# A change to a kernel

A Trainium2 kernel in raw Bass. Each change is traced through the code before it is run; then its result is given, and at the end why.

## The inputs

From the reference program:

~~~python
D_MODEL = 1024
BATCH = 1
SEQ = 256
DEPTH = 2
N_HEADS = 16
HEAD_DIM = D_MODEL // N_HEADS
NSA_KV_HEADS = 4
NSA_GROUP = N_HEADS // NSA_KV_HEADS
CMP_BLOCK = 32
CMP_STRIDE = 16
CMP_HIDDEN = 256
SEL_BLOCK = 64
SEL_TOPK = 16
WINDOW = 512
NSA_QBLOCK = 64
FOX_QBLOCK = 128
D_FF = int(round(8 * D_MODEL / 3 / 256)) * 256
N_BUCKETS = 32
MAX_DISTANCE = 128
N_A_LAYERS = DEPTH // 2
N_B_LAYERS = DEPTH - N_A_LAYERS
HD = N_HEADS * HEAD_DIM
KVD = NSA_KV_HEADS * HEAD_DIM
NSA_IN = HD + 6 * KVD + 3 * N_HEADS
EPS = 1e-6
NEG_INF = -1e30
SEL_FORCE = 1e4
kernel_name = 'yoco_nsa_fox_macaron_trunk'
_drawn_inputs = setup_inputs
def setup_inputs(seed: int = 0) -> dict:
    key = jax.random.key(seed)
    ks = jax.random.split(key, 17)
    nrm = jax.random.normal
    f32 = jnp.float32
    x = nrm(ks[0], (BATCH, SEQ, D_MODEL), f32)
    norm_g = 1.0 + 0.05 * nrm(ks[1], (DEPTH, 3, D_MODEL), f32)
    ffn_w_in = nrm(ks[2], (DEPTH, 2, D_MODEL, 2 * D_FF), f32) * D_MODEL ** -0.5
    ffn_w_out = nrm(ks[3], (DEPTH, 2, D_FF, D_MODEL), f32) * D_FF ** -0.5
    nsa_w_in = nrm(ks[4], (N_A_LAYERS, D_MODEL, NSA_IN), f32) * D_MODEL ** -0.5
    nsa_cmp_pos = 0.5 * nrm(ks[5], (N_A_LAYERS, 2, CMP_BLOCK, HEAD_DIM), f32)
    nsa_cmp_w1 = nrm(ks[6], (N_A_LAYERS, 2, CMP_BLOCK * HEAD_DIM, CMP_HIDDEN), f32) * (CMP_BLOCK * HEAD_DIM) ** -0.5
    nsa_cmp_w2 = nrm(ks[7], (N_A_LAYERS, 2, CMP_HIDDEN, HEAD_DIM), f32) * CMP_HIDDEN ** -0.5
    nsa_w_out = nrm(ks[8], (N_A_LAYERS, HD, D_MODEL), f32) * HD ** -0.5
    rel_bias = 0.5 * nrm(ks[9], (N_BUCKETS, N_HEADS), f32)
    kv_norm_g = 1.0 + 0.05 * nrm(ks[10], (D_MODEL,), f32)
    fox_w_kvf = jnp.concatenate([nrm(ks[11], (D_MODEL, 2 * HD), f32) * D_MODEL ** -0.5,
                                 0.1 * nrm(ks[12], (D_MODEL, N_HEADS), f32) * D_MODEL ** -0.5], axis=1)
    fox_b_f = 4.0 + 0.5 * nrm(ks[13], (N_HEADS,), f32)
    fox_w_q = nrm(ks[14], (N_B_LAYERS, D_MODEL, HD), f32) * D_MODEL ** -0.5
    fox_w_out = nrm(ks[15], (N_B_LAYERS, HD, D_MODEL), f32) * HD ** -0.5
    final_g = 1.0 + 0.05 * nrm(ks[16], (D_MODEL,), f32)
    return {'x': x, 'norm_g': norm_g, 'ffn_w_in': ffn_w_in, 'ffn_w_out': ffn_w_out,
            'nsa_w_in': nsa_w_in, 'nsa_cmp_pos': nsa_cmp_pos, 'nsa_cmp_w1': nsa_cmp_w1,
            'nsa_cmp_w2': nsa_cmp_w2, 'nsa_w_out': nsa_w_out, 'rel_bias': rel_bias,
            'kv_norm_g': kv_norm_g, 'fox_w_kvf': fox_w_kvf, 'fox_b_f': fox_b_f,
            'fox_w_q': fox_w_q, 'fox_w_out': fox_w_out, 'final_g': final_g}
def setup_inputs(seed=0):
    import zlib
    import numpy as np
    out = dict(_drawn_inputs(seed))
    spreads = {}
    factors = {'kv_norm_g': 4.158}
    for name, (base, spread) in spreads.items():
        noise = np.random.default_rng([zlib.crc32(name.encode()), seed]).standard_normal(out[name].shape)
        drawn = base * np.exp(spread * noise) if base else spread * noise
        out[name] = __import__('jax').numpy.asarray(drawn.astype(out[name].dtype))
    for name, factor in factors.items():
        out[name] = (out[name] * factor).astype(out[name].dtype)
    return out
~~~

## The kernel

This version passes the check below. Parts that the changes do not touch are left out, as marked.

~~~python
import math
from contextlib import ExitStack
import numpy as np
import concourse.bass as bass
from concourse import mybir
F32 = mybir.dt.float32
F32R = mybir.dt.float32r
ALU = mybir.AluOpType
ACT = mybir.ActivationFunctionType
AX = mybir.AxisListType
P = 128
SEQ, D = 256, 1024
NT = SEQ // P
KT = D // P
H, DH = 16, 64
G = 4
KVD = G * DH
DFF = 2816
FC = 256
NJ = DFF // FC
CMP_BLOCK, CMP_STRIDE, CMP_HIDDEN = 32, 16, 256
NCMP = (SEQ - CMP_BLOCK) // CMP_STRIDE + 1
GN = G * NCMP
HN = 8 * NCMP
NB, MAXD = 32, 128
NG = 3 * H
EPS = 1e-6
NEG = -1e30
SCALE = DH ** -0.5
VP = 2 * DH + 1
OS = DH + 2
# ... lines 32 to 38 stand in the diff
    for kind in KINDS:
        rows = [] if j == 0 else pending[:1] if kind == "n" else pending
        pending = pending[len(rows):] + ([j] if kind == "n" else [j, j + 1])
        found.append((kind, j, rows))
        j += 1 if kind == "n" else 2
    return found, pending
SEGMENTS, LAST_ROWS = segments()
STAGES = {j: i for i, (kind, j, rows) in enumerate(SEGMENTS)}
PAIRS = [j for kind, j, rows in SEGMENTS if kind == "s"]
def ffn_order():
    order = []
    for kind, j, rows in SEGMENTS:
        if kind == "n":
            order += [("a", j), ("b", j)] + [("o", r) for r in rows]
        else:
            order += [("M1", j), ("M5", j), ("o", rows[0]), ("M2", j), ("M6", j)]
            order += [("o", r) for r in rows[1:]] + [("M3", j), ("M7", j), ("M4", j)]
    return order + [("o", r) for r in LAST_ROWS]
ORDER = ffn_order()
UNIT_OF = {name: i for i, name in enumerate(ORDER)}
def hidden_blocks():
    where = {}
    for kind, j, rows in SEGMENTS:
        where[j] = 0 if kind == "s" or not rows else where[rows[0]]
        if kind == "s":
            where[j + 1] = 2
    return where
BLOCK_OF = hidden_blocks()
def turns_before(j):
    return sum(1 if kind == "n" else 2 for kind, i, rows in SEGMENTS if i < j)
NTURNS = turns_before(NJ)
NSEG = len(SEGMENTS)
FFN_UNITS = len(ORDER)
U_FFN0 = 0
U_NSA = U_FFN0 + FFN_UNITS
U_CMP = [U_NSA + 6, U_NSA + 10]
U_NSAQ = [U_NSA + 8, U_NSA + 12]
U_NSA_OUT = U_NSA + 14
U_FFN1 = U_NSA_OUT + 4
U_KV = U_FFN1 + FFN_UNITS
U_FFN2 = U_KV + 8
U_FOXQ = U_FFN2 + FFN_UNITS
U_FOX_OUT = U_FOXQ + 4
U_FFN3 = U_FOX_OUT + 4
U_END = U_FFN3 + FFN_UNITS
U_FFN = [U_FFN0, U_FFN1, U_FFN2, U_FFN3]
# ... lines 85 to 96 stand in the diff
    return loads
LOADS = ring_loads()
SPLITS = ["S1", "S2", "S4", "S3"]
TURNS = ["ffn0", "nsa", "ffn1", "kv", "ffn2", "fox", "ffn3"]
GAIN = {"ffn0": 0, "nsa": 1, "ffn1": 2, "ffn2": 3, "fox": 4, "ffn3": 5, "kv": 6}
NORMS = ["ffn0", "nsa", "ffn1", "kv", "fox", "ffn3", "final"]
ADDS = ["ffn0", "nsa", "ffn1", "ffn2", "fox", "ffn3"]
TILE0 = ["nsa", "kv", "fox"]
ADD_BEFORE = {"nsa": "ffn0", "ffn1": "nsa", "kv": "ffn1", "fox": "ffn2", "ffn3": "fox", "final": "ffn3"}
def added(name, t, half):
    before = ADD_BEFORE[name]
    return 4 * ADDS.index(before) + (2 * t + half if before.startswith("ffn") else 2 * half + t) + 1
CMP_PIECES = [(0, 0), (1, 0), (0, 1), (1, 1)]
def bucket_starts():
    dist = np.arange(SEQ)
    exact = NB // 2
    scaled = np.log(np.maximum(dist, 1).astype(np.float32) / np.float32(exact)).astype(np.float32)
    scaled = scaled / np.float32(math.log(MAXD / exact))
    large = np.minimum(exact + (scaled * np.float32(NB - exact)).astype(np.int32), NB - 1)
    bucket = np.where(dist < exact, dist, large)
    return [int(np.argmax(bucket == b)) for b in range(NB)] + [SEQ]
def yoco_trunk(nc, x, norm_g, ffn_w_in, ffn_w_out, nsa_w_in, nsa_cmp_pos, nsa_cmp_w1, nsa_cmp_w2,
               nsa_w_out, rel_bias, kv_norm_g, fox_w_kvf, fox_b_f, fox_w_q, fox_w_out, final_g, out):
    ctx = ExitStack()
    with ctx:
# ... lines 122 to 127 left out
        raw = [sb(f"raw{s}", [P, UNIT]) for s in range(RING)]
        whi = [sb(f"whi{s}", [P, UNIT], F32R) for s in range(RING)]
        wlo = [sb(f"wlo{s}", [P, UNIT], F32R) for s in range(RING)]
# ... lines 131 to 139 left out
        kT = sb("kT", [P, 8, SEQ])
# ... lines 141 to 145 left out
        low = sb("low", [P, 2048])
# ... lines 147 to 188 left out
        vblk = low[0:HN, 0:1024].rearrange("p (e h d) -> p e h d", e=2, h=8)
        pcT = low[0:HN, 1024:1536].rearrange("p (c n) -> p c n", c=4)
        biasc = low[:, 1536:1536 + NT * H * NCMP].rearrange("p (t h n) -> p t h n", t=NT, h=H)
        decay0 = low[:, :].rearrange("p (h n) -> p h n", h=H)
        pc = sa[:, :, :].rearrange("p t n -> p (t n)")[:, 0:NT * H * NCMP]
        pc4 = pc.rearrange("p (t h n) -> p t h n", t=NT, h=H)
        ctmp = low[:, 1536:2048].rearrange("p (h d) -> p h d", h=8)
        win_hi = fhi[:, 0:16 * GN]
        win_lo = flo[:, 0:16 * GN]
        gateT = gg[0:NG, 0, :]
        otmp = gg[:, :, :].rearrange("p b (t h d) -> p b t h d", t=2, h=2)
        gwhi, gwlo = bhi[:, 0, :], blo[:, 0, :]
        hidden_hi = fhi[:, :].rearrange("p (k n) -> p k n", k=4)
        hidden_lo = flo[:, :].rearrange("p (k n) -> p k n", k=4)
        b11, b12, b21, b22 = nat[:, 0:UNIT], nat[:, UNIT:2 * UNIT], xn[:, :, :].rearrange("p t n -> p (t n)"), work[:, 0:UNIT]
        qT = nat[:, 0:UNIT].rearrange("p (k n) -> p k n", n=SEQ)
        u3, c22 = work[:, UNIT:UNIT + CW], work[:, UNIT + CW:UNIT + 2 * CW]
        rstd_row = work[:, UNIT:UNIT + SEQ]
        sa_p = sa[:, :, :].rearrange("p t n -> p (t n)")
        c12 = gg[:, :, :].rearrange("p t n -> p (t n)")
        def quarter(m, a):
            i, j = int(a[1]) - 1, int(a[2]) - 1
            return m[:, 4 * j:4 * j + 4, i * P:(i + 1) * P]
        def four(m):
            return m.rearrange("p (k n) -> p k n", k=4)
        def token_block(name):
            if name in SPLITS:
                i = SPLITS.index(name)
                return four(bhi[:, i, :]), four(blo[:, i, :])
# ... lines 218 to 223 stand in the diff
        def of_ffn(u):
            for f, b in enumerate(U_FFN):
                if b <= u < b + FFN_UNITS:
                    return f, b, ORDER[u - b]
            return None, 0, ("", 0)
        def unit_source(u):
# ... lines 230 to 236 stand in the diff
        rfl = rows[:, 0:SEQ]
        raux = rows[:, SEQ:2 * SEQ]
        finalb = vx[:, 0:D]
        squares_out = work[:, D:2 * D]
        fexp = work[0:H, 0:SEQ]
        flog = work[0:H, SEQ:2 * SEQ]
        fcor = work[0:H, 2 * SEQ:3 * SEQ]
        frec = work[0:H, 3 * SEQ:4 * SEQ]
        acc = [ps(f"acc{i}") for i in range(4)]
        inb = [ps(f"inb{i}") for i in range(2)]
        tb = [ps(f"tb{i}") for i in range(2)]
        tbanks = [tb[0], tb[1], acc[2], acc[3]]
        s_raw = [sem(f"raw_loaded{s}") for s in range(RING)]
        s_first = sem("first_half_loaded")
        s_hi = sem("unit_hi")
        s_hi_part = sem("unit_hi_part")
        s_lo = sem("unit_lo")
        s_used = sem("unit_used")
        s_x = [sem(f"x_loaded{t}") for t in range(NT)]
        s_small = [sem(f"small_loaded{i}") for i in range(4)]
        s_small2 = sem("small_loaded_later")
        s_const = sem("consts")
        s_setup_t = sem("setup_turned")
        s_setup = sem("setup_copied")
# ... lines 261 to 276 left out
        s_tw = sem("weights_combined")
# ... lines 278 to 281 left out
        s_alo = sem("token_block_lo")
# ... lines 283 to 338 left out
        s_cadd = sem("cmp_added")
        s_oadd = sem("o_added")
        s_fa = sem("fl_abs_ready")
        s_fexp = sem("fl_exp_act")
        s_flog = sem("fl_log")
        s_neg = sem("neg_c_ready")
        s_cst = sem("neg_c_stored")
        s_cb = sem("neg_c_loaded")
        s_ct = sem("c_turned")
        s_cq = sem("c_by_query")
        s_decay = sem("decay_ready")
        s_fg = sem("final_gain")
        s_fin = sem("final_squares")
        s_rfin = sem("final_rstd")
        s_y = sem("y_ready")
        s_ya = sem("y_ready_act")
        s_out = sem("out_stored")
        s_step = sem("dve_step")
        s_pstep = sem("pool_step")
        s_ones = sem("value_ones")
        scratch_b = nc.dram_tensor("bias_rows_dram", [16, H, 512], F32).ap()
        scratch_c = nc.dram_tensor("neg_c_dram", [H, SEQ], F32).ap()
        block = ctx.enter_context(nc.Block())
        @block.sync
# ... lines 363 to 371 stand in the diff
                    sp.dma_start(dst, src).then_inc(s_raw[slot], 16)
            def ffn_in(f, j, half, u):
                w = ffn_w_in[f // 2, f % 2][half * 512:(half + 1) * 512, :]
                w = w.rearrange("(k p) n -> p k n", p=P)
                r = raw[LOADS[u][0]][:, :].rearrange("p (k n) -> p k n", k=4)
                return [(r[:, :, 0:FC], w[:, :, j * FC:(j + 1) * FC]),
                        (r[:, :, FC:2 * FC], w[:, :, j * FC + DFF:(j + 1) * FC + DFF])]
            def ffn_out(f, j, u):
                w = ffn_w_out[f // 2, f % 2]
                r = raw[LOADS[u][0]][:, :].rearrange("p (k n) -> p k n", k=2)
                return [(r[:, k, :], w[j * FC + k * P:j * FC + (k + 1) * P, :]) for k in range(2)]
            def pair_in(f, j, i, n, to, arrived):
                c0 = j * FC + n * DFF
                w = ffn_w_in[f // 2, f % 2][i * 512:(i + 1) * 512, c0:c0 + CW].rearrange("(k p) n -> p k n", p=P)
                r = to.rearrange("p (k n) -> p k n", k=4)
                for k in (0, 2):
                    sp.dma_start(r[:, k:k + 2], w[:, k:k + 2]).then_inc(arrived, 16)
            def pair_weights(f, n, i):
                b, j = U_FFN[f], PAIRS[n]
                if i == 0 and n == 0:
                    if f == 0:
                        sp.wait_ge(s_setup_t, 2)
                    if f in (1, 2):
                        sp.wait_ge(s_rt, 8 * f)
                    sp.wait_ge(s_sumsq, NT * NORMS.index("kv" if f == 2 else f"ffn{f}") + NT)
                elif i == 0:
                    u = b + UNIT_OF["M7", PAIRS[n - 1]]
                    sp.wait_ge(s_tw, 4 * (len(PAIRS) * f + n))
                    sp.wait_ge(s_lo, u + 1)
                if i == 0:
                    pair_in(f, j, 0, 0, b11, s_b11)
                elif i == 1:
                    pair_in(f, j, 0, 1, b12, s_b12)
                elif i == 2:
                    pair_in(f, j, 1, 1, b22, s_b22)
                else:
                    pair_in(f, j, 1, 0, b21, s_b21)
            def ffn(f):
                b, n, i = U_FFN[f], 0, None
                for u, (kind, j) in enumerate(ORDER, b):
                    if u == 0:
                        (ra, wa), (rb, wb) = ffn_in(0, 0, 0, 0)
                        for k, arrived in ((0, s_first), (2, s_raw[0])):
                            for r, w in ((ra, wa), (rb, wb)):
                                sp.dma_start(r[:, k:k + 2], w[:, k:k + 2]).then_inc(arrived, 16)
                        sp.dma_start(xs[:, 1, :], x[0, P:2 * P, :]).then_inc(s_x[1], 16)
                    elif kind in "ab":
                        load(u, ffn_in(f, j, "ab".index(kind), u))
                    elif kind == "o":
                        load(u, ffn_out(f, j, u))
                    if n < len(PAIRS) and (kind, j) == (("o", 0) if n == 0 else ("b", PAIRS[n - 1] + 2)):
                        i = 0
                    if i is not None and kind in "abo":
                        for i in range(i, i + LOADS_AT_ONCE):
                            pair_weights(f, n, i)
                        i += 1
                        if i == 4:
                            n, i = n + 1, None
            def matrix(w, b, chunks):
                for c, col in enumerate(chunks):
# ... lines 432 to 438 stand in the diff
            matrix(nsa_w_in[0], U_NSA, [D, D + 2 * KVD, D + 4 * KVD])
            for xk in range(2):
# ... lines 441 to 447 stand in the diff
            ffn(1)
            matrix(fox_w_kvf, U_KV, [0, CW, 2 * CW, 3 * CW])
            ffn(2)
            matrix(fox_w_q[0], U_FOXQ, [0, CW])
            matrix(fox_w_out[0], U_FOX_OUT, [0, CW])
            ffn(3)
            for t in range(NT):
                for n, done in enumerate([s_y, s_ya]):
                    cols = slice(n * CW, (n + 1) * CW)
                    sp.wait_ge(done, t + 1)
                    sp.dma_start(out[0, t * P:(t + 1) * P, cols], xn[:, t, cols]).then_inc(s_out, 16)
            sp.wait_ge(s_out, 16 * 2 * NT)
        @block.tensor
        def _(pe):
            def turn(name, t):
                for e in range(2):
                    if name == "ffn0":
                        pe.wait_ge(s_x[t], 16)
                    elif name != "ffn2":
                        pe.wait_ge(s_xadd, added(name, t, e))
                    for k in range(4):
                        mm = pe.transpose(tbanks[2 * t + e][:, k * P:(k + 1) * P],
                                          xs[:, t, (4 * e + k) * P:(4 * e + k + 1) * P], ident[:, :])
                    mm.then_inc(s_tt, 1)
# ... lines 472 to 475 left out
            def rows_of(slot, half, t, k, o):
                tok = slice(t * P, (t + 1) * P)
                kk = 4 * half + k
                return three(o, thi[:, kk, tok], tlo[:, kk, tok], whi[slot][:, k * CW:(k + 1) * CW],
                             wlo[slot][:, k * CW:(k + 1) * CW], kk == 0, kk == KT - 1)
            def rows4(slot, half, t, o, wait_third=None):
                for k in range(4):
                    if k == 2 and wait_third:
                        pe.wait_ge(*wait_third)
                    mm = rows_of(slot, half, t, k, o)
                return mm
            def unit_in(slot, half, banks, need):
                pe.wait_ge(s_lo, need)
                for t in range(NT):
                    mm = rows4(slot, half, t, banks[t][:, :])
                mm.then_inc(s_used, 1)
            def unit(b, c, half, banks):
                u = b + 2 * c + half
                unit_in(u % RING, half, banks, u + 1)
            def first_chunk_of_all(banks):
# ... lines 496 to 500 left out
                pe.wait_ge(s_lo, 1)
# ... lines 502 to 505 left out
                pe.wait_ge(s_lo, 2)
# ... lines 507 to 509 left out
            def first_chunk(b, banks, name, banks_free=None):
                for t in range(NT):
                    for half in range(2):
                        u = b + half
                        pe.wait_ge(s_tlo, 4 * TURNS.index(name) + 2 * t + half + 1)
                        pe.wait_ge(s_lo, u + 1)
                        if half == 0 and banks_free:
                            pe.wait_ge(*banks_free[t])
                        mm = rows4(u % RING, half, t, banks[t][:, :])
# ... lines 519 to 524 left out
            def last_chunk(b, banks, following, banks_free=None):
                for t in range(NT):
                    for half in range(2):
                        u = b + half
                        pe.wait_ge(s_lo, u + 1)
                        mm = rows4(u % RING, half, t, banks[t][:, :])
# ... lines 531 to 538 left out
            def rstd_rows(name):
                pe.wait_ge(s_rstd, NORMS.index(name) + 1)
# ... lines 541 to 544 left out
            def out_columns(u, j, t, n, k, first=False, last=False):
# ... lines 546 to 548 left out
                return three(acc[2 * t + n][:, :], hidden_hi[:, kh, tok], hidden_lo[:, kh, tok],
                             whi[u % RING][:, col], wlo[u % RING][:, col], first, last)
            def out_rows(f, j):
                u = U_FFN[f] + UNIT_OF["o", j]
                pe.wait_ge(s_lo, u + 1)
# ... lines 554 to 559 left out
            def out_last(u, j, t):
                for n in range(2):
                    out_columns(u, j, t, n, 0)
                    mm = out_columns(u, j, t, n, 1, last=True)
                    mm.then_inc(s_used if (t, n) == (1, 1) else s_out_bank, 1)
            def product(f, j, name, a, bank, start, stop):
                u = U_FFN[f] + UNIT_OF[name, j]
                a_hi, a_lo = token_block(a)
                pe.wait_ge(s_lo, u + 1)
                for k in range(4):
                    col = slice(k * CW, (k + 1) * CW)
                    mm = three(bank[:, :], a_hi[:, k], a_lo[:, k], whi[u % RING][:, col], wlo[u % RING][:, col],
# ... lines 572 to 591 left out
            def ffn_chunk(f, j, rows):
                b, i = U_FFN[f], STAGES[j]
                kind, before, _ = SEGMENTS[i - 1]
                pairs = len(PAIRS) * f + sum(p < j for p in PAIRS)
                u = b + UNIT_OF["a", j]
                pe.wait_ge(s_lo, u + 1)
                if kind == "s":
                    pe.wait_ge(s_u3, pairs)
                rows4(u % RING, 0, 0, inb[0][:, :])
                if kind == "s":
                    pe.wait_ge(s_c21, pairs)
                rows4(u % RING, 0, 1, inb[1][:, :]).then_inc(s_used, 1)
# ... lines 604 to 608 left out
                unit_in((u + 1) % RING, 1, inb, u + 2)
# ... lines 610 to 612 left out
            def ffn_pair(f, j, rows):
                n = len(PAIRS) * f + PAIRS.index(j) + 1
                product(f, j, "M1", "A11", inb[1], True, False)
                if j == PAIRS[0]:
                    pe.wait_ge(s_alo, 4 * f + 1)
# ... lines 618 to 621 left out
                if j == PAIRS[0]:
                    pe.wait_ge(s_alo, 4 * f + 2)
# ... lines 624 to 626 left out
                if j == PAIRS[0]:
                    pe.wait_ge(s_alo, 4 * f + 3)
                pe.wait_ge(s_m5, n)
                product(f, j, "M3", "S4", tb[1], False, True)
                if j == PAIRS[0]:
                    pe.wait_ge(s_alo, 4 * f + 4)
# ... lines 633 to 636 left out
                product(f, j, "M4", "A22", inb[1], True, True)
            def ffn(f, following=None):
                b = U_FFN[f]
# ... lines 640 to 644 left out
                for kind, j, rows in SEGMENTS[1:]:
# ... lines 646 to 649 left out
                j, last = LAST_ROWS
                u = b + FFN_UNITS - 2
                pe.wait_ge(s_lo, u + 1)
# ... lines 653 to 655 left out
                pe.wait_ge(s_lo, u + 2)
                pe.wait_ge(s_glo, NTURNS * f + NTURNS)
                out_last(u + 1, last, 0)
# ... lines 659 to 665 left out
                out_last(u + 1, last, 1)
# ... lines 667 to 672 left out
            def round_(r, parts):
# ... lines 674 to 676 left out
                for k, src in enumerate(parts):
# ... lines 678 to 686 left out
            def scores(n, kidx, p):
                if n % 16 >= 2:
                    pe.wait_ge(s_nmax, n - 1)
                for t in (1, 0):
                    keys = (t + 1) * P
                    c0 = 0 if t else SEQ
                    for h in range(2):
                        rows = slice(h * DH, (h + 1) * DH)
                        mm = pe.matmul(acc[2 * (n % 2) + h][:, c0:c0 + keys], qT[rows, p, t * P:(t + 1) * P],
                                       kT[rows, kidx, 0:keys], start=True, stop=True)
                mm.then_inc(s_qk, 1)
            def turn_probs(n, n_first):
# ... lines 699 to 701 left out
                for h in range(2):
                    parts = [h * P, 2 * P + h * SEQ, 2 * P + h * SEQ + P]
                    for i, c in enumerate(parts):
# ... lines 705 to 745 left out
            def project_first(b, first):
                pe.wait_ge(s_lo, b + 1)
                pe.wait_ge(s_olo, first + 2)
                rows4(b % RING, 0, 0, acc[0][:, :])
            def project_out(b, first, following):
                rows4(b % RING, 0, 1, acc[1][:, :]).then_inc(s_used, 1)
                turn_o(3, first)
                pe.wait_ge(s_lo, b + 2)
                pe.wait_ge(s_olo, first + 3)
                rows4((b + 1) % RING, 1, 0, acc[0][:, :], (s_olo, first + 4))
                rows4((b + 1) % RING, 1, 1, acc[1][:, :]).then_inc(s_used, 1)
# ... lines 757 to 792 left out
            def compress(xk, i):
                u = U_CMP[xk] + i
                pe.wait_ge(s_lo, u + 1)
                for k in range(8):
# ... lines 797 to 799 left out
                    mm = three(acc[xk][0:GN, 0:CMP_HIDDEN], win_hi[:, win], win_lo[:, win],
                               whi[u % RING][:, col], wlo[u % RING][:, col], c == 0, c == 15)
# ... lines 802 to 951 left out
        def _(act):
            def hi(u):
# ... lines 954 to 956 left out
                if u in LOADS:
                    act.wait_ge(s_raw[LOADS[u][0]], 32 * LOADS[u][1])
                elif kind in ("M1", "M2", "M3"):
                    arrived = {"M1": s_b11, "M2": s_b21, "M3": s_b22}[kind]
                    act.wait_ge(arrived, 32 * (len(PAIRS) * f + PAIRS.index(j) + 1))
                else:
                    done = ["M5", "M7", "M6", "M4"].index(kind) + 1
                    act.wait_ge(s_tw, 4 * (len(PAIRS) * f + PAIRS.index(j)) + done)
                if u >= RING:
                    act.wait_ge(s_used, u - RING + 1)
                act.copy(whi[u % RING][:, :], unit_source(u)).then_inc(s_hi, 1)
            def hi_quarter(u, i):
                slot, count, last = LOADS[u]
                if i == 0:
                    act.wait_ge(s_raw[slot], 32 * count)
                    act.wait_ge(s_used, u - RING + 1)
                c = slice(i * CW, (i + 1) * CW)
                act.copy(whi[u % RING][:, c], raw[slot][:, c]).then_inc(s_hi if i == 3 else s_hi_part, 1)
# ... lines 975 to 981 left out
            def rms(name):
                act.wait_ge(s_sumsq, NT * NORMS.index(name) + NT)
                act.activation(ss[:, NT:2 * NT], ss[:, 0:NT], ACT.Sqrt, bias=epst[:, :],
                               scale=1.0 / D).then_inc(s_rms, 1)
            def normed(name):
                act.wait_ge(s_rstd, NORMS.index(name) + 1)
            def turned_half(name, t, e):
                tok = slice(t * P, (t + 1) * P)
                bank = tbanks[2 * t + e]
                act.wait_ge(s_tt, 4 * TURNS.index(name) + 2 * t + e + 1)
# ... lines 992 to 1014 left out
                act.wait_ge(s_gt, NTURNS * f + turns_before(j) + 1)
                k = BLOCK_OF[j]
                act.copy(hidden_hi[:, k:k + 2, :].rearrange("p k n -> p (k n)"), tb[0][:, :]).then_inc(s_ghi, 1)
            def pair_hidden_hi(f, j, t):
                act.wait_ge(s_gt, NTURNS * f + turns_before(j) + t + 1)
                act.copy(hidden_hi[:, :, t * P:(t + 1) * P], four(tb[0][:, :])).then_inc(s_ghi, 1)
            def tokens_hi(f, name):
                act.wait_ge(s_as, 4 * f + ["S1", "S3", "S2", "S4"].index(name) + 1)
                act.copy(token_block(name)[0], whole_block(f, name)).then_inc(s_ahi, 1)
            def ffn_chunk(f, j, rows):
                b, i = U_FFN[f], STAGES[j]
                kind, before, _ = SEGMENTS[i - 1]
                a = b + UNIT_OF["a", j]
                if kind == "s":
                    pair_hidden_hi(f, before, 1)
                elif before == 0:
                    chunk_hidden_hi(f, 0)
                    act.wait_ge(s_rrow, f + 1)
                    act.copy(rstd_row, tb[1][:, 0:SEQ]).then_inc(s_rc, 1)
                hi(a + 3)
                act.wait_ge(s_g, 2 * (NSEG * f + i))
                act.wait_ge(s_used, a + 2)
                for t in range(NT):
                    silu_tile(t)
                hi(a + 4)
# ... lines 1040 to 1046 stand in the diff
                        hi(u + 3)
            def ffn_pair(f, j, rows):
                b, i = U_FFN[f], STAGES[j]
                m = {name: b + UNIT_OF[name, j] for name in ("M1", "M5", "M2", "M6", "M3", "M7", "M4")}
                act.wait_ge(s_used, m["M1"] + 1)
                if j == PAIRS[0]:
                    act.wait_ge(s_an, 2 * f + 2)
                act.mul(u3, inb[1][:, :], rstd[:, 0:1]).then_inc(s_m1, 1)
                hi(m["M1"] + 3)
                act.wait_ge(s_used, m["M5"] + 1)
                if j == PAIRS[0]:
                    act.wait_ge(s_as, 4 * f + 3)
                    act.wait_ge(s_alo, 4 * f + 1)
                act.copy(c22, tb[1][:, :]).then_inc(s_m5, 1)
                hi(m["M5"] + 3)
                hi(m["M5"] + 4)
                act.wait_ge(s_used, m["M2"] + 1)
                act.wait_ge(s_g, 2 * (NSEG * f + i))
                act.activation(sa_p, inb[1][:, :], ACT.Silu, scale=rstd[:, 0:1]).then_inc(s_silu, 1)
                hi(m["M2"] + 3)
                hi(m["M6"] + 3)
                for r in rows[1:]:
                    hi(m["M6"] + 4)
                hi(m["M3"] + 3)
                hi(m["M7"] + 3)
                pair_hidden_hi(f, j, 0)
                act.wait_ge(s_c21, len(PAIRS) * f + PAIRS.index(j) + 1)
                act.wait_ge(s_g, 2 * (NSEG * f + i) + 1)
                act.activation(sa_p, u3, ACT.Silu).then_inc(s_silu, 1)
                hi(m["M4"] + 3)
            def ffn(f):
                b = U_FFN[f]
# ... lines 1079 to 1085 left out
                for kind, j, rows in SEGMENTS[1:]:
# ... lines 1087 to 1090 left out
                hi(b + FFN_UNITS)
# ... lines 1092 to 1124 left out
            for i, (dst, src) in enumerate([
# ... lines 1126 to 1135 left out
            for k in range(2):
                act.copy(whi[0][:, k * CW:(k + 1) * CW], raw[0][:, k * CW:(k + 1) * CW]).then_inc(s_half0, 1)
            act.wait_ge(s_raw[0], 32)
            act.copy(whi[0][:, UNIT // 2:UNIT], raw[0][:, UNIT // 2:UNIT]).then_inc(s_hi, 1)
# ... lines 1140 to 1210 left out
            for r in range(2):
                lower(4 + r, kT[0:DH, 2 * r:2 * r + 2, :])
# ... lines 1213 to 1215 left out
            for r in range(2):
                lower(6 + r, kT[0:DH, 4 + 2 * r:6 + 2 * r, :])
# ... lines 1218 to 1269 left out
            for i in range(2):
                lower(12 + i, kT[0:DH, 2 * i:2 * i + 2, :])
            hi(U_KV + 6)
            for i in range(2, 4):
                lower(12 + i, kT[0:DH, 2 * i:2 * i + 2, :])
# ... lines 1275 to 1278 left out
            act.wait_ge(s_tile0, TILE0.index("kv") + 1)
# ... lines 1280 to 1325 left out
        def _(dve):
# ... lines 1327 to 1331 left out
            def lo(u):
# ... lines 1333 to 1335 left out
                dve.tensor_tensor(wlo[u % RING][:, :], unit_source(u),
                                  whi[u % RING][:, :].bitcast(F32), ALU.subtract).then_inc(s_lo, 1)
            def lo_quarter(u, i, first):
# ... lines 1339 to 1343 left out
                ins = dve.tensor_tensor(wlo[u % RING][:, c], raw[LOADS[u][0]][:, c],
                                        whi[u % RING][:, c].bitcast(F32), ALU.subtract)
                if i == 3:
                    ins.then_inc(s_lo, 1)
            def root(name):
                dve.wait_ge(s_rms, NORMS.index(name) + 1)
                step(dve.reciprocal(rstd[:, :], ss[:, NT:2 * NT]))
                dve.tensor_scalar(rstd_q[:, :], rstd[:, 0:1], SCALE, None, ALU.mult).then_inc(s_rstd, 1)
            def turned_half(name, t, e):
                tok = slice(t * P, (t + 1) * P)
                bank = tbanks[2 * t + e]
                dve.wait_ge(s_thi, 4 * TURNS.index(name) + 2 * t + e + 1)
                for k in range(4):
                    g = GAIN[name] * KT + 4 * e + k
                    ins = dve.scalar_tensor_tensor(
                        out=tlo[:, 4 * e + k, tok], in0=bank[:, k * P:(k + 1) * P], scalar=gains[:, g:g + 1],
                        in1=thi[:, 4 * e + k, tok].bitcast(F32), op0=ALU.mult, op1=ALU.subtract)
# ... lines 1361 to 1364 left out
            def o_lo(g, first):
                dve.wait_ge(s_ohi, first + g + 1)
                ks = slice(2 * g, 2 * g + 2)
                dve.tensor_tensor(tlo[:, ks, :].rearrange("p k n -> p (k n)"), inb[1][:, :],
                                  thi[:, ks, :].rearrange("p k n -> p (k n)").bitcast(F32),
                                  ALU.subtract).then_inc(s_olo, 1)
# ... lines 1371 to 1373 left out
                lo(u)
                turned(name, 1)
                lo(u + 1)
                root(name)
            def hidden_tile(n, t, banks=inb):
                dve.wait_ge(s_silu, n + 1)
                dve.scalar_tensor_tensor(out=gg[:, t, :], in0=banks[t][:, FC:2 * FC], scalar=rstd[:, t:t + 1],
                                         in1=sa[:, t, :], op0=ALU.mult, op1=ALU.mult).then_inc(s_g, 1)
            def chunk_hidden_lo(f, j):
                dve.wait_ge(s_ghi, NTURNS * f + turns_before(j) + 1)
                k = BLOCK_OF[j]
                dve.tensor_tensor(hidden_lo[:, k:k + 2, :].rearrange("p k n -> p (k n)"), tb[0][:, :],
                                  hidden_hi[:, k:k + 2, :].rearrange("p k n -> p (k n)").bitcast(F32),
                                  ALU.subtract).then_inc(s_glo, 1)
            def pair_hidden_lo(f, j, t):
                dve.wait_ge(s_ghi, NTURNS * f + turns_before(j) + t + 1)
                tok = slice(t * P, (t + 1) * P)
                dve.tensor_tensor(hidden_lo[:, :, tok], four(tb[0][:, :]), hidden_hi[:, :, tok].bitcast(F32),
                                  ALU.subtract).then_inc(s_glo, 1)
            def tokens_lo(f, name):
                dve.wait_ge(s_ahi, 4 * f + SPLITS.index(name) + 1)
                a_hi, a_lo = token_block(name)
                dve.tensor_tensor(a_lo, whole_block(f, name), a_hi.bitcast(F32), ALU.subtract).then_inc(s_alo, 1)
            def t1_weights(f, j):
# ... lines 1398 to 1404 stand in the diff
                dve.wait_ge(s_tw, 4 * n - 3)
                dve.tensor_tensor(b12, b22, b12, ALU.subtract).then_inc(s_tw, 1)
            def t2_weights(f, j):
                n = len(PAIRS) * f + PAIRS.index(j) + 1
                dve.wait_ge(s_tw, 4 * n - 2)
                dve.tensor_tensor(b11, b12, b11, ALU.add).then_inc(s_tw, 1)
            def t4_weights(f, j):
# ... lines 1412 to 1418 stand in the diff
                a = b + UNIT_OF["a", j]
                pair = SEGMENTS[i + 1][1] if SEGMENTS[i + 1:i + 2] and SEGMENTS[i + 1][0] == "s" else None
                if kind == "s":
                    pair_hidden_lo(f, before, 1)
                elif before == 0:
                    chunk_hidden_lo(f, 0)
                if pair:
                    t1_weights(f, pair)
                lo(a + 3)
                dve.wait_ge(s_gt, NTURNS * f + turns_before(j))
                for t in range(NT):
                    hidden_tile(2 * (NSEG * f + i) + t, t)
                if pair:
                    t3_weights(f, pair)
                lo(a + 4)
                if pair:
                    t2_weights(f, pair)
# ... lines 1436 to 1442 stand in the diff
                        lo(u + 3)
            def ffn_pair(f, j, rows):
                b, i = U_FFN[f], STAGES[j]
                n = len(PAIRS) * f + PAIRS.index(j) + 1
                m = {name: b + UNIT_OF[name, j] for name in ("M1", "M5", "M2", "M6", "M3", "M7", "M4")}
                lo(m["M1"] + 3)
                t4_weights(f, j)
                lo(m["M5"] + 3)
                lo(m["M5"] + 4)
                lo(m["M2"] + 3)
                dve.wait_ge(s_used, m["M6"] + 1)
                dve.wait_ge(s_m1, n)
                dve.wait_ge(s_gt, NTURNS * f + turns_before(j))
                dve.tensor_tensor(c12, inb[0][:, :], u3, ALU.add).then_inc(s_u2, 1)
                lo(m["M6"] + 3)
                for r in rows[1:]:
                    lo(m["M6"] + 4)
                dve.wait_ge(s_used, m["M3"] + 1)
                dve.wait_ge(s_u2, n)
                dve.tensor_tensor(c12, tb[1][:, :], c12, ALU.add).then_inc(s_c12, 1)
                dve.wait_ge(s_c12, n)
                dve.wait_ge(s_silu, 2 * (NSEG * f + i) + 1)
                dve.tensor_tensor(c12, c12, sa_p, ALU.mult).then_inc(s_g, 1)
                lo(m["M3"] + 3)
# ... lines 1467 to 1473 left out
                dve.wait_ge(s_used, m["M4"] + 1)
# ... lines 1475 to 1479 left out
                lo(m["M4"] + 3)
            def ffn(f):
                b = U_FFN[f]
# ... lines 1483 to 1487 left out
                for kind, j, rows in SEGMENTS[1:]:
# ... lines 1489 to 1492 left out
                lo(b + FFN_UNITS)
                ffn_add(f, 0)
            def ffn_add(f, t):
                for n in range(2):
                    if (t, n) == (1, 1):
                        dve.wait_ge(s_used, U_FFN[f] + FFN_UNITS)
# ... lines 1499 to 1503 left out
            def mixer_add(name, b, c, t):
                if c == 1 and t == 0:
                    dve.wait_ge(s_tile0, TILE0.index(name) + 1)
# ... lines 1507 to 1540 left out
            def output(n, p, branch, direct):
# ... lines 1542 to 1544 left out
                if branch is None:
# ... lines 1546 to 1551 left out
                if branch is None:
# ... lines 1553 to 1562 left out
            def items(n0, count, pair, table0, branch, between):
                for i in range(1, count + 1):
                    if i + 2 < count:
                        add_max(n0 + i + 2, pair(i + 2), table0)
                    if i >= 2:
                        output(n0 + i - 1, pair(i - 1), branch(i - 1), i <= 8)
# ... lines 1569 to 1574 left out
            for k in range(2):
                dve.wait_ge(s_half0, k + 1)
                dve.tensor_tensor(wlo[0][:, k * CW:(k + 1) * CW], raw[0][:, k * CW:(k + 1) * CW],
                                  whi[0][:, k * CW:(k + 1) * CW].bitcast(F32), ALU.subtract).then_inc(s_half1, 1)
            dve.wait_ge(s_hi, 1)
            dve.tensor_tensor(wlo[0][:, UNIT // 2:UNIT], raw[0][:, UNIT // 2:UNIT],
                              whi[0][:, UNIT // 2:UNIT].bitcast(F32), ALU.subtract).then_inc(s_lo, 1)
# ... lines 1582 to 1594 left out
            dve.tensor_tensor(gwlo[:, 0:KT * NG], gate_w[:, :, :].rearrange("p k n -> p (k n)"),
                              gwhi[:, 0:KT * NG].bitcast(F32), ALU.subtract).then_inc(s_tailw, 1)
# ... lines 1597 to 1634 left out
            def window_lo(xk):
                dve.wait_ge(s_fhi, xk + 1)
                dve.wait_ge(s_fsum, xk + 1)
                dve.tensor_tensor(win_lo, fsum[:, xk, :], win_hi.bitcast(F32),
                                  ALU.subtract).then_inc(s_flo, 1)
# ... lines 1640 to 1648 left out
            for r in range(2):
                upper(4 + r, kT[DH:P, 2 * r:2 * r + 2, :])
# ... lines 1651 to 1654 left out
            for r in range(2):
                upper(6 + r, kT[DH:P, 4 + 2 * r:6 + 2 * r, :])
# ... lines 1657 to 1678 left out
            def cmp_shift():
# ... lines 1680 to 1683 left out
                dve.tensor_tensor(pcr, pcr, cmx[:, :].unsqueeze(2).broadcast_to([P, NT * H, NCMP]),
                                  ALU.subtract).then_inc(s_csh, 1)
# ... lines 1686 to 1734 left out
            dve.tensor_tensor(gwlo[:, 0:KT * H], fl_w[:, :, :].rearrange("p k n -> p (k n)"),
                              gwhi[:, 0:KT * H].bitcast(F32), ALU.subtract).then_inc(s_tailw, 1)
# ... lines 1737 to 1753 left out
            for i in range(2):
                upper(12 + i, kT[DH:P, 2 * i:2 * i + 2, :])
            step(dve.tensor_scalar(fcor, fcor, -1.0, None, ALU.add))
            step(dve.tensor_tensor(fcor, fexp, fcor, ALU.subtract))
# ... lines 1758 to 1760 left out
            step(dve.tensor_tensor(flog, rfl, flog, ALU.subtract))
# ... lines 1762 to 1765 left out
            for i in range(2, 4):
                upper(12 + i, kT[DH:P, 2 * i:2 * i + 2, :])
# ... lines 1768 to 1808 left out
            for t in range(NT):
# ... lines 1810 to 1813 left out
                dve.wait_ge(s_rms, NORMS.index("final") + t + 1)
# ... lines 1815 to 1819 left out
        def _(pool):
# ... lines 1821 to 1844 left out
            def token_sums(f):
                m = whole_tokens(f)
                turned = 4 * TURNS.index(f"ffn{f}")
# ... lines 1848 to 1863 left out
                pool.tensor_tensor(a21, a11, a21, ALU.subtract).then_inc(s_as, 1)
                pool.wait_ge(s_as, 4 * f + 2)
                pool.tensor_tensor(a11, four(c22), a11, ALU.subtract).then_inc(s_as, 1)
                pool.wait_ge(s_as, 4 * f + 3)
                pool.tensor_tensor(a12, a12, a11, ALU.subtract).then_inc(s_as, 1)
# ... lines 1869 to 1895 left out
            step(pool.memset(biasc, NEG))
            end = CMP_BLOCK - 1
            pool.tensor_copy(biasc[:, 1], bias[:, :, end:end + (NCMP - 1) * CMP_STRIDE + 1:CMP_STRIDE])
            pool.tensor_copy(biasc[:, 0, :, 0:7],
                             bias[:, :, P + end:P + end + 6 * CMP_STRIDE + 1:CMP_STRIDE]).then_inc(s_biasc, 1)
            for c, (t, e) in enumerate(CMP_PIECES):
                pool.wait_ge(s_on, 4 * e + 4)
                pool.wait_ge(s_cog, c + 1)
                o = onat[:, t, 8 * e:8 * e + 8, :]
                pool.tensor_tensor(o, o, ctmp, ALU.add).then_inc(s_cadd, 1)
            pool.wait_ge(s_cadd, len(CMP_PIECES))
            for n in range(8, 16):
                pool.wait_ge(s_on, n + 1)
                o = onat[:, :, 2 * (n % 8):2 * (n % 8) + 2, :]
                pool.tensor_tensor(o, o, otmp[:, n % 2], ALU.add).then_inc(s_oadd, 1)
            pool.wait_ge(s_pv, 16)
            pool.memset(vx[:, :].rearrange("p (i n) -> p i n", n=VP)[:, :, DH], 1.0).then_inc(s_ones, 1)
            token_sums(1)
            pool.wait_ge(s_neg, 1)
            pool.dma_start(scratch_c, raux).then_inc(s_cst, 16)
            pool.wait_ge(s_cst, 16)
            pool.dma_start(bias[:, :, :].rearrange("p h n -> p (h n)"),
                           bass.AP(tensor=scratch_c.tensor, offset=0, ap=[[0, P], [1, H * SEQ]])
                           ).then_inc(s_cb, 16)
# ... lines 1920 to 1926 stand in the diff
                step(pool.tensor_tensor(d0, d1[:, :, 0:P], cmask_h, ALU.add))
                pool.tensor_tensor(d0, d0, cq[:, 0, h:h + 4].unsqueeze(2).broadcast_to([P, 4, P]), ALU.add)
                step(pool.tensor_tensor(d1, d1, cq[:, 1, h:h + 4].unsqueeze(2).broadcast_to([P, 4, SEQ]),
                                        ALU.add))
                pool.tensor_tensor(d1[:, :, P:SEQ], d1[:, :, P:SEQ], cmask_h, ALU.add).then_inc(s_decay, 1)
            pool.wait_ge(s_on, 24)
            pool.dma_start(finalb, final_g.partition_broadcast(P)).then_inc(s_fg, 16)
            token_sums(3)
_INS = ["x", "norm_g", "ffn_w_in", "ffn_w_out", "nsa_w_in", "nsa_cmp_pos", "nsa_cmp_w1", "nsa_cmp_w2",
        "nsa_w_out", "rel_bias", "kv_norm_g", "fox_w_kvf", "fox_b_f", "fox_w_q", "fox_w_out", "final_g"]
def kernel(**inputs):
    import concourse.bacc as bacc
    from concourse.bass_utils import run_bass_kernel_spmd
    nc = bacc.Bacc("TRN2", target_bir_lowering=False, num_devices=1)
    arrays, args = {}, []
    for name in _INS:
        a = np.ascontiguousarray(inputs[name])
        arrays[f"in_{name}"] = a
        args.append(nc.dram_tensor(f"in_{name}", a.shape, mybir.dt.from_np(a.dtype), kind="ExternalInput").ap())
    out = nc.dram_tensor("out", (1, SEQ, D), F32, kind="ExternalOutput").ap()
    yoco_trunk(nc, *args, out)
    r = run_bass_kernel_spmd(nc, [arrays], core_ids=[0])
    return r.results[0]["out"]
~~~

## The check

Each version is built for the chip and then run in the instruction-level simulator with its race detector on. The run must end, and the outputs must be finite and agree with the reference within bounds. A version can fail by a data race, a semaphore race, a deadlock, NaN or inf, wrong values, a read of memory that it has not written, or a refusal by the build. The simulator fills memory that was never written with NaN and refuses most reads of bytes that still belong to an earlier tile. The race detector takes semaphore waits and drains, with what follows from them, as order. Queue order serves between TensorE's matmuls and transposes, except in the row-tile case below; on another engine it does not order a compute instruction's write after an earlier compute instruction's read, whatever the distance. It also counts as data races, when nothing orders them, two engines on one PSUM bank and 32-partition quadrant, reads included; two matmuls from different row tiles of one tiling mode into one bank and quadrant; and two Pool instructions in which different Q7 cores both read or both write the same 16 partitions, the cores being counted from each operand's start partition. A wait on an engine's compute instruction covers its earlier compute instructions. Most reads of SBUF or PSUM bytes last written under another tensor's name are refused, padding included.

## Change 1, to the kernel above

~~~diff
--- before.py
+++ after.py
@@ -32,7 +32,7 @@
 CW = 512
 UNIT = 4 * CW
 RING = 3
-KINDS = "nnnsnnsnn"
+KINDS = "nnnnsnnsn"
 LOADS_AT_ONCE = 1
 def segments():
     pending, j, found = [], 0, []
@@ -85,12 +85,8 @@
 def ring_loads():
     count, last, loads = [0] * RING, [None] * RING, {}
     for u in range(U_END):
-        slot = u % RING
-        for b in U_FFN:
-            if b <= u < b + FFN_UNITS:
-                plain = [i for i, (kind, j) in enumerate(ORDER) if kind in "abo"]
-                slot = (b + plain.index(u - b) % 2) % RING if u - b in plain else None
-        if slot is not None:
+        if not any(b <= u < b + FFN_UNITS and ORDER[u - b][0] not in "abo" for b in U_FFN):
+            slot = len(loads) % RING
             count[slot] += 1
             loads[u] = (slot, count[slot], last[slot])
             last[slot] = u
@@ -218,6 +214,8 @@
             return quarter(thi, name), quarter(tlo, name)
         def whole_tokens(f):
             return low[:, :].rearrange("p (k n) -> p k n", k=KT) if f == 2 else kT[:, :, :]
+        def combined(f):
+            return low[:, :] if f == 2 else kT[:, :, :].rearrange("p k n -> p (k n)")
         def whole_block(f, name):
             m = whole_tokens(f)
             return {"S1": four(c22), "S2": quarter(m, "A11"), "S4": quarter(m, "A12"), "S3": quarter(m, "A21")}[name]
@@ -230,7 +228,7 @@
             if u in LOADS:
                 return raw[LOADS[u][0]][:, :]
             f, b, (kind, j) = of_ffn(u)
-            x = raw[(b + 2) % RING][:, :]
+            x = combined(f)
             return {"M1": b11, "M2": b21, "M3": b22, "M5": x, "M6": b11, "M7": b12, "M4": x}[kind]
         onat = xn[:, :, :].rearrange("p t (h d) -> p t h d", h=H)
         rows = low[0:H, 0:512]
@@ -363,9 +361,6 @@
         def _(sp):
             def load(u, halves):
                 slot, count, last = LOADS[u]
-                for b in U_FFN:
-                    if u == b + FFN_UNITS + 2:
-                        last = b + UNIT_OF["M4", PAIRS[-1]]
                 if last is not None:
                     sp.wait_ge(s_lo, last + 1)
                 for dst, src in halves:
@@ -432,7 +427,7 @@
                     for i in range(2):
                         u = b + 2 * c + i
                         wr = w[i * 512:(i + 1) * 512, col:col + CW].rearrange("(k p) n -> p k n", p=P)
-                        r = raw[u % RING][:, :].rearrange("p (k n) -> p k n", k=4)
+                        r = raw[LOADS[u][0]][:, :].rearrange("p (k n) -> p k n", k=4)
                         load(u, [(r[:, 0:2], wr[:, 0:2]), (r[:, 2:4], wr[:, 2:4])])
             sp.dma_start(xs[:, 0, :], x[0, 0:P, :]).then_inc(s_x[0], 16)
             ffn(0)
@@ -441,7 +436,7 @@
                 for i in range(2):
                     u = U_CMP[xk] + i
                     wr = nsa_cmp_w1[0, xk, i * 1024:(i + 1) * 1024, :].rearrange("(k p) n -> p k n", p=P)
-                    r = raw[u % RING][:, :].rearrange("p (k n) -> p k n", k=8)
+                    r = raw[LOADS[u][0]][:, :].rearrange("p (k n) -> p k n", k=8)
                     load(u, [(r[:, 0:4], wr[:, 0:4]), (r[:, 4:8], wr[:, 4:8])])
                 matrix(nsa_w_in[0], U_NSAQ[xk], [xk * CW])
             matrix(nsa_w_out[0], U_NSA_OUT, [0, CW])
@@ -1040,7 +1035,7 @@
                 for r in rows:
                     u = b + UNIT_OF["o", r]
                     chunk_hidden_hi(f, j)
-                    if SEGMENTS[i + 1:i + 2] and SEGMENTS[i + 1][1] == PAIRS[0]:
+                    if SEGMENTS[i + 2:i + 3] and SEGMENTS[i + 2][1] == PAIRS[0]:
                         for name in SPLITS:
                             tokens_hi(f, name)
                     if u + 3 < b + FFN_UNITS:
@@ -1398,7 +1393,8 @@
                 n = len(PAIRS) * f + PAIRS.index(j) + 1
                 dve.wait_ge(s_b11, 32 * n)
                 dve.wait_ge(s_b12, 32 * n)
-                dve.tensor_tensor(raw[(U_FFN[f] + 2) % RING][:, :], b12, b11, ALU.subtract).then_inc(s_tw, 1)
+                dve.wait_ge(s_alo, 4 * f + 4)
+                dve.tensor_tensor(combined(f), b12, b11, ALU.subtract).then_inc(s_tw, 1)
             def t3_weights(f, j):
                 n = len(PAIRS) * f + PAIRS.index(j) + 1
                 dve.wait_ge(s_b22, 32 * n)
@@ -1412,7 +1408,7 @@
                 n = len(PAIRS) * f + PAIRS.index(j) + 1
                 dve.wait_ge(s_b21, 32 * n)
                 dve.wait_ge(s_tw, 4 * n - 1)
-                dve.tensor_tensor(raw[(U_FFN[f] + 2) % RING][:, :], b21, b11, ALU.subtract).then_inc(s_tw, 1)
+                dve.tensor_tensor(combined(f), b21, b11, ALU.subtract).then_inc(s_tw, 1)
             def ffn_chunk(f, j, rows):
                 b, i = U_FFN[f], STAGES[j]
                 kind, before, _ = SEGMENTS[i - 1]
@@ -1436,7 +1432,7 @@
                 for r in rows:
                     u = b + UNIT_OF["o", r]
                     chunk_hidden_lo(f, j)
-                    if pair == PAIRS[0]:
+                    if SEGMENTS[i + 2:i + 3] and SEGMENTS[i + 2][1] == PAIRS[0]:
                         for name in SPLITS:
                             tokens_lo(f, name)
                     if u + 3 < b + FFN_UNITS:
@@ -1920,7 +1916,7 @@
             pool.wait_ge(s_cb, 16)
             pool.wait_ge(s_cq, 1)
             token_sums(2)
-            pool.wait_ge(s_alo, 12)
+            pool.wait_ge(s_lo, U_FFN[2] + UNIT_OF["M4", PAIRS[-1]] + 1)
             cmask_h = cmask[:, :].unsqueeze(1).broadcast_to([P, 4, P])
             for h in range(0, H, 4):
                 d0, d1 = decay0[:, h:h + 4, :], bias[:, h:h + 4, :]
~~~

### Trace

1. The hunks, in order.
 - `KINDS` becomes "nnnnsnnsn", so pairs move from chunks 3 and 7 to chunks 4 and 8.
 - `ring_loads` gives loads the slot `len(loads) % RING`; M units get none.
 - `combined(f)` is new: flat `kT`, or `low` for f == 2.
 - `unit_source` takes M5 and M4 from `combined(f)`.
 - `load` loses its special `last`.
 - `matrix` and the compress loads use `raw[LOADS[u][0]]`.
 - ACT `tokens_hi` tests `SEGMENTS[i + 2]`.
 - `t1_weights` gains a wait on `s_alo` and writes `combined`; `t4_weights` writes `combined`.
 - DVE `tokens_lo` tests `SEGMENTS[i + 2]`.
 - Pool waits on `s_lo` instead of `s_alo` 12 before `decay0`.

2. Segments by hand: n0 [], n1 [0], n2 [1], n3 [2], s4 [3], n6 [4], n7 [5], s8 [6,7], n10 [8], `LAST_ROWS` [9,10]. ORDER: a0 b0 at 0,1; three units each for n1 to n3, up to 10; M1 11, M5 12, o3 13, M2 14, M6 15, M3 16, M7 17, M4 18; n6 19-21; n7 22-24; M1 25, M5 26, o6 27, M2 28, M6 29, o7 30, M3 31, M7 32, M4 33; n10 34-36; o9 37, o10 38. There are 39 units, NSEG is 9 and NTURNS is 11, as before, so every `U_` base stays.

3. Are `hi` and `lo` still called once per unit, in order? Chunk n3 (a = 8) makes 11, 12, 13. Pair 4 makes M1+3 = 14, M5+3 = 15, M5+4 = 16, M2+3 = 17, M6+3 = 18, none for `rows[1:]`, then 19, 20, 21. Pair 8 makes 28, 29, 30, 31, 32, 33 (`M6 + 4`), 34, 35, 36. Chunk n10 makes 37 and 38; its row has u+3 = 39 and is skipped, and `hi(b + FFN_UNITS)` takes 39. The sequence is whole.

4. Hidden blocks: 0 for chunks 0 to 4, 2 for 5, 0 for 6, 2 for 7, 0 for 8, 2 for 9, 0 for 10. Chunk 10 reuses block 0 after o8 and leaves row 9 in block 2; chunk 7 reuses block 2 after o5. The allocation follows retirement. PE's precise turn and tail waits are left out. Printed `s_glo` asks for `NTURNS * f + NTURNS` before the last row, and the turn total still equals that.

5. Can the final chunk follow a pair? ACT and DVE take `kind == "s"` and call `pair_hidden_*(f, before, 1)`; PE waits on `s_u3` and `s_c21` with `pairs` = 2f+2 for j = 10, which both pairs supply. Every printed lookup past the end is a guarded slice, so i = 8 reads nothing out of range.

6. Raw ring. Loads 0 to 10 use slots 0,1,2,0,...; unit 13 is load 11, unit 19 load 12, unit 20 load 13. Unit 20 takes slot 1, last held by unit 10, and waits `s_lo` 11, which follows both the ACT and DVE reads. Each FFN has 25 loads, so unit 39 is load 25, slot 1, though 39 % 3 is 0. Is any printed consumer still on `u % RING` for raw? `unit_source`, `hi_quarter`, `lo_quarter`, `matrix`, compress, `ffn_in` and `ffn_out` all index `LOADS`. Literal `raw[0]` is unit 0, slot 0; its two DMAs on `s_raw[0]` make the awaited 32. `whi` and `wlo` keep `u % RING` on both producer and consumer.

7. The removed `last = ... M4` protected a raw slot that held combined weights. No M source is in raw now, so each slot's own `last` suffices.

8. First write to `combined`: `t1_weights` runs in n3 (i = 3). The token test on i + 2 fires at i = 2, since SEGMENTS[4] is (s, 4), and n2 has one row, so the four `tokens_lo` are earlier on DVE. Is a queued earlier read enough? No, but `dve.wait_ge(s_alo, 4 * f + 4)` is added. Each `tokens_lo` waits `s_ahi`, and ACT waits up to `s_as` 4f+4, so the ACT, DVE and Pool accesses of the token quarters precede the write. PE's A and S operands come from `thi`, `bhi` and their low parts, not from this tensor.

9. M5 source overwritten by t4: `t4_weights` waits `s_tw` 4n-1, which is t2's increment. t2 is issued after `lo(a + 4)`, that is unit 12, and a wait covers that engine's earlier instructions; `lo(12)` itself followed `hi(12)`. Ordered.

10. M4 source (unit 18) overwritten by the second t1 in n7. SP's gate names only M7: `s_lo` 18, one short of `lo(18)`. Does that leave a race? In `ffn_pair`, DVE executes `dve.wait_ge(s_used, m["M4"] + 1)`; PE increments that after `product` waited `s_lo` 19. Hence ACT's and DVE's reads of unit 18 both precede the later t1. The gap suspected at SP is closed through PE.

11. SP progress: the first pair's four loads go with units 4, 5, 6, 7; the second's with 20, 21, 22, 23, since `PAIRS[0] + 2` is 6. At unit 20, SP needs t4 and `s_lo` 18; those need units up to 17, and the plain ones (13 and below) are already loaded. No cycle. Overwritten `b11`, `b12`, `b21`, `b22` have their M units at or below 17, and t4's reads are covered by `s_tw`.

12. Lifetime of `kT`. After FFN 0 and 1, key writes follow projections whose PE units waited on `s_lo` beyond M4, so both reads are finished. Fox keys must survive FFN 2, and `combined(2)` is `low`. In FFN 3, `token_sums(3)` already claims `kT` after `s_on` 24. Both views are F32 with 2048 columns, written and read under the same tensor name; no space is added.

13. Lifetime of `low` in FFN 2: `token_sums(2)` follows `s_cst`, `s_cb` and `s_cq`, so earlier rows are done with there. The full-width t1 write follows `s_alo` 12. Pool's `decay0` waits `s_lo` 104+33+1 = 138, which is `lo` of the last M4 and covers `hi` through it, t4, and the earlier `tokens_lo`. Would Pool stall the FFN? Its next token sums belong to FFN 3, so FFN 2 does not need it.

14. No printed line shows a fault. The riskiest new access is the second t1's write over the M4 weights, closed by `dve.wait_ge(s_used, m["M4"] + 1)`. Remaining risk sits in PE lines left out around the hidden turns and the tail. The forecast is a pass.

Verdict before the run: it passes the check (chance of passing: 84 in 100).

### Result

The version passed the check.

## Why change 1 passed

A near version failed with a data race:

~~~text
RaceCondition: Single-core race (core 0)
WRITE(low) without proper synchronization with prior op WRITE(low) which is Pool instruction #117, but this WRITE is only synchronized with Pool instructions through #116.
Prior Instruction I-9341 :  PL TensorTensor wait:S[token_block_lo]>=12 out=[dt.float32@low_set:[[2048, 128], [1, 512]]] in=[dt.float32@bias_set:[[4096, 128], [256, 4], [1, 128]], dt.float32@cmask_set:[[128, 128], [0, 4], [1, 128]]] op=AluOpType.add  update:S[pool_step]++1
[cut]
~~~

From that version to this one:

~~~diff
--- before.py
+++ after.py
@@ -1917,5 +1917,5 @@
             pool.wait_ge(s_cq, 1)
             token_sums(2)
-            pool.wait_ge(s_alo, 12)
+            pool.wait_ge(s_lo, U_FFN[2] + UNIT_OF["M4", PAIRS[-1]] + 1)
             cmask_h = cmask[:, :].unsqueeze(1).broadcast_to([P, 4, P])
             for h in range(0, H, 4):
~~~

The easiest place to break is FFN 2, where `combined(f)` is `low`. DVE writes the M5 weights there in `t1_weights` and the M4 weights in `t4_weights`, once per pair, and `hi` and `lo` read them through `unit_source`. Pool then writes `decay0`, also all of `low`. In the version before this change the combined weights lay in a raw slot, so `low` was free after the token blocks and `pool.wait_ge(s_alo, 12)` was enough.

The near version kept that wait. The first t1 waits for the same value, `dve.wait_ge(s_alo, 4 * f + 4)`, which is 12 for f = 2, so that value puts neither writer after the other. The message shows the Pool side: Pool TensorTensor I-9341, `S[token_block_lo]>=12`, writes 512 columns per partition from `bias` plus `cmask`, the first `decay0` step. The other WRITE(low) is synchronised only through Pool #116. It is likely a combined-weight write, probably the first t1; the message does not name it.

The passing line `pool.wait_ge(s_lo, U_FFN[2] + UNIT_OF["M4", PAIRS[-1]] + 1)` waits for 104 + 33 + 1 = 138. That is the low part of the last M4, after every t1 and t4 of FFN 2 and the reads of their results. The rule comes from the message and code: two engines writing the same bytes need a wait. The Trainium skill's overview also calls unsynced concurrent access a hazard.

On a chip. No chip run of this version is shown, and a pass in the simulator leaves that open.

The trace in hindsight. The forecast was right. Step 13 decided it: it found `s_lo` 138 and what it covers, the t4 writes, the earlier token blocks and the copies into `whi`. The near run confirms that the old wait is not enough.

Recounted: 39 units per FFN, 25 loads, U_FFN2 = 104, second pair at units 25 to 33, unit 20 as load 13 in slot 1.

Step 14 named the second t1 over the M4 weights as the riskiest access; step 10 closes that properly, while the near run shows the Pool wait to be the fragile line. Steps 4, 6 and 12 rested partly on left-out lines (PE turns, the start of `lo`, key writes). The pass settles them for the simulator.

To carry over. When a change moves a scratch buffer onto memory that a later phase on another engine overwrites, check that the later phase waits for the last read and write of the new use, not for the event that freed the memory before.
